# A change to a kernel

A Trainium2 kernel in Tile for eight cores. Each change is traced through the code before it is run; then its result is given, and at the end why.

## The inputs

From the reference program:

~~~python
D_MODEL = 1024
BATCH = 1
SEQ = 1024
DEPTH = 1
N_META = 16
CHUNK = 64
HG_HEADS = 4
HG_DK = 128
HG_DV = 128
GDN_HEADS = 4
GDN_DK = 128
GDN_DV = 128
CONV_W = 4
HG_WIDTH = HG_HEADS * HG_DK
GDN_WIDTH = GDN_HEADS * GDN_DV
D_MIX = HG_WIDTH + GDN_WIDTH
IN_COLS = 4 * HG_WIDTH + 4 * GDN_WIDTH + 2 * GDN_HEADS
EPS = 1e-6
kernel_name = "hymba_hgrn2_gated_deltanet_layer"
_drawn_inputs = setup_float32
def setup_float32(seed: int = 0) -> dict:
    key = jax.random.key(0)
    ks = jax.random.split(key, 14)
    f32 = jnp.float32
    x = jax.random.normal(ks[0], (BATCH, SEQ, D_MODEL), f32)
    meta_tokens = jax.random.normal(ks[1], (N_META, D_MODEL), f32)
    norm_w = 1.0 + 0.02 * jax.random.normal(ks[2], (DEPTH, D_MODEL), f32)
    w_in = jax.random.normal(ks[3], (DEPTH, D_MODEL, IN_COLS), f32) * D_MODEL ** -0.5
    conv_w = jax.random.normal(ks[4], (DEPTH, CONV_W, 3 * GDN_WIDTH), f32) * CONV_W ** -0.5
    hg_lb_logits = 0.5 * jax.random.normal(ks[5], (DEPTH + 1, HG_WIDTH), f32)
    hg_norm_w = 1.0 + 0.02 * jax.random.normal(ks[6], (DEPTH, HG_DV), f32)
    gdn_A_log = jnp.log(jax.random.uniform(ks[7], (DEPTH, GDN_HEADS), f32, 1.0, 16.0))
    dt = jnp.exp(jax.random.uniform(ks[8], (DEPTH, GDN_HEADS), f32, jnp.log(0.001), jnp.log(0.1)))
    gdn_dt_bias = dt + jnp.log(-jnp.expm1(-dt))
    gdn_norm_w = 1.0 + 0.02 * jax.random.normal(ks[9], (DEPTH, GDN_DV), f32)
    w_out = jax.random.normal(ks[10], (DEPTH, D_MIX, D_MODEL), f32) * D_MIX ** -0.5
    final_norm_w = 1.0 + 0.02 * jax.random.normal(ks[11], (D_MODEL,), f32)
    return {"x": x, "meta_tokens": meta_tokens, "norm_w": norm_w, "w_in": w_in, "conv_w": conv_w,
            "hg_lb_logits": hg_lb_logits, "hg_norm_w": hg_norm_w, "gdn_A_log": gdn_A_log,
            "gdn_dt_bias": gdn_dt_bias, "gdn_norm_w": gdn_norm_w, "w_out": w_out,
            "final_norm_w": final_norm_w}
def setup_float32(seed=0):
    import zlib
    import numpy as np
    out = dict(_drawn_inputs(seed))
    spreads = {}
    factors = {'norm_w': 3.43, 'hg_norm_w': 7.387, 'gdn_norm_w': 7.229, 'final_norm_w': 2.829}
    for name, (base, spread) in spreads.items():
        noise = np.random.default_rng([zlib.crc32(name.encode()), seed]).standard_normal(out[name].shape)
        drawn = base * np.exp(spread * noise) if base else spread * noise
        out[name] = __import__('jax').numpy.asarray(drawn.astype(out[name].dtype))
    for name, factor in factors.items():
        out[name] = (out[name] * factor).astype(out[name].dtype)
    return out
def setup_inputs():
    return {k: jnp.asarray(v).astype(jnp.bfloat16) for k, v in setup_float32(0).items()}
~~~

## The kernel

This version passes the check below. Parts that the changes do not touch are left out, as marked.

~~~python
import numpy as np
from concourse import mybir, bass
from concourse.libnrt import PhysicalAddress, get_dma_mask_from_physical, logical_to_physical_core_id
ACT = mybir.ActivationFunctionType
ALU = mybir.AluOpType
BF = mybir.dt.bfloat16
F32 = mybir.dt.float32
U16 = mybir.dt.uint16
NEG = -30000.0
SET_SILU = "silu_and_others"
SET_LNEXP = "natural_log_exp_and_others"
SET_EXP = "exp_and_others"
T = 528
NT = 264
EPS = 1e-6
def input_shard_spec():
    return {}
def _rank_target(arm, rank):
    l = arm.logical
    t = logical_to_physical_core_id(l - l % 8 + rank, arm.node_id_4)
    pa = PhysicalAddress.from_phys(t, node_id=arm.node_id_4)
    return pa.pnc, pa.rid, get_dma_mask_from_physical(arm.pa.phys, t)
# ... lines 23 to 55 left out
def kernel(tc, ins, outs):
    with tc.manual_schedule():
        _kernel(tc, ins, outs)
def _kernel(tc, ins, outs):
    nc = tc.nc
    out = outs[0]
    V, S, G, PE, SP = nc.vector, nc.scalar, nc.gpsimd, nc.tensor, nc.sync
# ... lines 63 to 67 left out
    with ExitStack() as es:
# ... lines 69 to 72 left out
        def sb(name, shape, dt=BF):
            return P1.tile(shape, dt, name=name)
        def psb(name):
            return psP.tile([128, 512], F32, name=name, tag="b")
        def ps(name, shape=(128, 512), dt=F32):
            return psM.tile(list(shape), dt, name=name, tag="m")
        cw = cb_np.shape[1]
        CB = sb("CB", [128, cw])
        CF = sb("CF", [128, 24], F32)
        def C(k):
            o, n = off[k]
            return CB[:, o:o + n]
        ident = C("ident")
# ... lines 86 to 98 left out
        S.dma_start(out=CB[:, 0:n0], in_=cb_d[:, 0:n0])
        S.dma_start(out=xp[16:32, :], in_=x[0, 496:512, :])
# ... lines 101 to 107 left out
        wraw = {}
        def load_w(name, base, t=None):
            if t is None:
                t = sb("w_" + name, [128, 8, 128])
            wraw[name] = t
            SP.dma_start(out=t[:, :, 0:128], in_=w_in[0, :, bass.ds(j128 + base, 128)].rearrange("(k p) c -> p k c", p=128))
        def load_x(i):
            SP.dma_start(out=xt[i][:], in_=x[0, bass.ds(half * 512 + 128 * i, 128), :])
# ... lines 116 to 152 left out
        AT = sb("AT", [128, 4, 128])
        gout = sb("gout", [128, 7, 1024])
        LV = (1, 2, 4, 8, 16, 32, 64)
# ... lines 156 to 163 left out
        def eps_rsqrt(o, ssq, n, parts):
            t = P2.tile([128, 1], F32, name="rs_t", tag="rs_t")
            S.activation(t[0:parts], ssq, ACT.Ln, scale=1.0 / n, bias=epst[0:parts])
            S.activation(o, t[0:parts], ACT.Exp, scale=-0.5)
# ... lines 168 to 171 left out
        def conv_diag(nm, eng):
            g = {"gq": 0, "gk": 1, "gv": 2}[nm]
            for tap in range(4):
                c = 3 * tap + g
                eng.tensor_scalar(dg[nm, tap][:], ident, cvw[:, c:c + 1], 1.0, op0=ALU.mult, op1=ALU.mult)
# ... lines 177 to 182 left out
        RB = sb("RB", [128, T], F32)
# ... lines 184 to 186 left out
        def x_sq(i):
            xx, n = (xp, 32) if i == 0 else (xt[i - 1], 128)
            S.activation(scrA[0:n], xx[:], ACT.Square, accum_out=ssq[0:n, i:i + 1])
        def x_rs(a, b):
            t = P2.tile([128, 5], F32, name="rs_x", tag="rs_x")
            S.activation(t[:, a:b], ssq[:, a:b], ACT.Ln, scale=1.0 / 1024, bias=epst[:])
            S.activation(rs[:, a:b], t[:, a:b], ACT.Exp, scale=-0.5)
        def x_split(a, b):
            V.tensor_copy(rsb[:, 0, a:b], rs[:, a:b])
            V.tensor_tensor(rsb[:, 1, a:b], rs[:, a:b], rsb[:, 0, a:b], op=ALU.subtract)
        def x_rb(h):
            p = rbp[h] = ps("rb%d" % h)
            parts = [(0, 0, 32, selm[:]), (16, 1, 128, ident), (144, 2, 128, ident[:, 0:120])] if h == 0 else \
                [(0, 2, 128, ident[:, 120:128]), (8, 3, 128, ident), (136, 4, 128, ident)]
            for o, c, k, r in parts:
                n = r.shape[-1]
                for i in range(2):
                    PE.matmul(p[:, o:o + n], lhsT=rsb[0:k, i, c:c + 1].to_broadcast([k, 128]), rhs=r, start=(i == 0), stop=(i == 1), skip_group_check=True)
            if h == 0:
                for i in range(2):
                    PE.matmul(p[0:16, 300:301], lhsT=selm[:], rhs=rsb[0:32, i, 0:1], start=(i == 0), stop=(i == 1), skip_group_check=True)
        def x_rbc(h):
            S.copy(RB[:, h * NT:(h + 1) * NT], rbp[h][:, 0:NT])
            if h == 0:
                S.copy(rst[0:16, 4:5], rbp[0][0:16, 300:301])
        def x_tr(i):
            if i < 4:
                pt = ps("pt%d" % i, (128, 8, 128), BF)
                for k in range(8):
                    PE.transpose(pt[:, k, :], xt[i][:, k * 128:(k + 1) * 128], ident)
            else:
                pt = ps("ptp", (128, 8, 16), F32)
                for k in range(8):
                    PE.matmul(pt[:, k, :], lhsT=xp[0:32, k * 128:(k + 1) * 128], rhs=selm[:], start=True, stop=True)
            uts[i] = pt
        def x_ev(i):
            o, n = (16 + 128 * i, 128) if i < 4 else (0, 16)
            V.tensor_tensor(uT[:, :, o:o + n], uts[i][:], nwb[:].unsqueeze(2).to_broadcast([128, 8, n]), op=ALU.mult)
        def proj_half(w, p, h):
            for k in range(8):
                PE.matmul(p, lhsT=w[:, k, 0:128], rhs=uT[:, k, h * NT:(h + 1) * NT], start=(k == 0), stop=(k == 7))
        pjs = {}
        def proj_raw_pe(nm, h):
            pjs[nm, h] = ps("pj_%s%d" % (nm, h), (128, NT))
            proj_half(wraw[nm], pjs[nm, h][:], h)
        def raw_evac(nm, h):
            V.tensor_tensor(raw[nm][:, 3 + h * NT:3 + (h + 1) * NT], pjs[nm, h][:], RB[:, h * NT:(h + 1) * NT], op=ALU.mult)
        def proj_raw(nm, h):
            proj_raw_pe(nm, h)
            raw_evac(nm, h)
        cvT = {nm: sb(nm + "T", [128, T]) for nm in ("gk", "gq", "gv")}
        def conv_half(nm, h):
            pcv = ps("cv_%s%d" % (nm, h), (128, NT))
            for tap in range(4):
                PE.matmul(pcv[:], lhsT=dg[nm, tap][:], rhs=raw[nm][:, h * NT + tap:h * NT + tap + NT], start=(tap == 0), stop=(tap == 3))
            S.activation(cvT[nm][:, h * NT:(h + 1) * NT], pcv[:], ACT.Silu)
        cq = sb("cq", [128, T], F32)
        def conv_v(h, taps=range(4), E=None):
            E = E or V
            o = cq[:, h * NT:(h + 1) * NT]
            for tap in taps:
                i = raw["gq"][:, h * NT + tap:h * NT + tap + NT]
                w = cvw[:, 3 * tap:3 * tap + 1]
                if tap == 0:
                    E.tensor_scalar(o, i, w, 1.0, op0=ALU.mult, op1=ALU.mult)
                else:
                    E.scalar_tensor_tensor(o, i, w, o, op0=ALU.mult, op1=ALU.add)
        def silu_q(h):
            S.activation(cvT["gq"][:, h * NT:(h + 1) * NT], cq[:, h * NT:(h + 1) * NT], ACT.Silu)
        def warm(n):
            pw_ = ps("pwarm")
            for _ in range(n):
                PE.matmul(pw_[:], lhsT=wz[:, 0:128], rhs=wz[:], start=True, stop=True)
# ... lines 260 to 266 left out
        kdB = sb("kdB", [128, 5, 128])
        ukv = sb("ukv", [128, 5, 256])
        uw = sb("uw", [128, 5, 256])
        KinT = sb("KinT", [128, 5, 128])
        ZX = {b: sb("ZX%d" % b, [128, 128]) for b in (1, 2, 4, 8)}
        WXs = sb("WXs", [128, 2, 128])
        def dummy(t, n, w=512):
            for _ in range(n):
                PE.matmul(t[:, 0:w], lhsT=wz[:, 0:128], rhs=wz[:, 0:w], start=True, stop=True)
# ... lines 276 to 283 left out
        pn = ps("pn", (128, 8), BF)
        PE.transpose(pn[:], prn[:], ident[0:8, 0:8])
        V.tensor_copy(nwb[:], pn[:])
        V.tensor_copy(mcol[:].unsqueeze(2), CF[0:32, 0:24].rearrange("p (a r) -> p a r", a=3)[:, 1:2, bass.ds(vp, 1)])
        V.tensor_scalar(selm[:], C("sel")[0:32, :], mcol[:], None, op0=ALU.mult)
        x_tr(0)
        x_tr(4)
# ... lines 291 to 297 left out
        proj_raw_pe("gk", 0)
        pp = psb("pp")[:, 0:29].bitcast(BF)
        PE.transpose(pp, prm[:], ident[0:58, 0:58])
        x_tr(3)
        V.tensor_copy(pc[:], pp)
        V.tensor_copy(cvw[:].unsqueeze(2), pc[:, 0:48].rearrange("p (a h) -> p a h", h=4)[:, :, bass.ds(jv, 1)])
        conv_diag("gk", G)
        conv_diag("gq", G)
        for t in (vh, Am, kdB, ukv, uw, KinT):
            G.memset(t[:, 4, :], 0.0)
        for b in (1, 2, 4, 8):
# ... lines 309 to 329 left out
        def pv_mm(c):
            o, n = chunks[c]
            bnk, col = (c // 2, 130 * (c % 2)) if c < 4 else (0, 260)
            for k in range(8):
                PE.matmul(pvt[bnk][:, col:col + 130], lhsT=uT[:, k, o:o + 128], rhs=wvab[:, k, :], start=(k == 0), stop=(k == 7))
        chunks = [(16 + 128 * c, 128) for c in range(4)] + [(0, 16)]
        conv_half("gq", 1)
        pv_mm(4)
# ... lines 338 to 354 left out
        SP.dma_start(out=fnw[:], in_=ins["final_norm_w"][:].unsqueeze(0).to_broadcast([128, 1024]))
        kT, qT, vgT = cvT["gk"], cvT["gq"], cvT["gv"]
        sqk = sb("sqk", [128, T])
        sqq = sb("sqq", [128, T])
        V.tensor_tensor(sqk[:], kT[:], kT[:], op=ALU.mult)
        V.tensor_tensor(sqq[:], qT[:], qT[:], op=ALU.mult)
        S.preload_act_table_set(SET_LNEXP)
# ... lines 362 to 365 left out
        for c in range(4):
            pv_mm(c)
        pst = ps("pst")
        for c, (o, n) in enumerate(chunks):
            PE.matmul(pst[:, c:c + 1], lhsT=sqk[:, o:o + 128], rhs=C("ones")[:, 0:1], start=True, stop=True)
            PE.matmul(pst[:, 5 + c:6 + c], lhsT=sqq[:, o:o + 128], rhs=C("ones")[:, 0:1], start=True, stop=True)
        PE.matmul(pst[:, 16:32], lhsT=kT[:, 0:128], rhs=kT[:, 0:16], start=True, stop=True)
        aexp = sb("aexp", [128, 4], F32)
        e1 = sb("e1", [128, 2, 5], F32)
# ... lines 375 to 380 left out
        YI = [[psb("Y00"), psb("Y01")], None]
        def act1(o, i, fn, **k3):
            def go():
                S.activation(o, i, fn, **k3)
            return go
        hold = {}
        def f_k():
            S.activation(kf[:], fE[:], ACT.Exp, scale=-1.0, bias=lbt[:, 3:4])
            def post():
                V.tensor_scalar(kf[:, 0:16], kf[:, 0:16], m128, None, op0=ALU.mult)
                G.tensor_copy(kh[:], kf[:])
            return [post]
        f_e = act1(fE[:], fE[:], ACT.Exp)
        f_l = act1(fE[:], fE[:], ACT.Ln, bias=1.0)
        def conv_gv(h):
            pcv = ps("cv_gv%d" % h, (128, NT))
            for tap in range(4):
                PE.matmul(pcv[:], lhsT=dg["gv", tap][:], rhs=raw["gv"][:, h * NT + tap:h * NT + tap + NT], start=(tap == 0), stop=(tap == 3))
            hold["cv", h] = pcv
            return None
        def gv_t(h):
            def go():
                o = gvE[:, h * NT:(h + 1) * NT]
                S.activation(o, hold["cv", h][:], ACT.Tanh, scale=0.5)
                return [lambda: V.scalar_tensor_tensor(vgT[:, h * NT:(h + 1) * NT], o, 1.0, hold["cv", h][:], op0=ALU.add, op1=ALU.mult)]
            return go
        def proj_unit(nm, h):
            p = ps("pj_%s%d" % (nm, h), (128, NT))
            proj_half(wraw[nm], p[:], h)
            return p
        for c in range(2):
            PE.matmul(YI[0][0][:, 128 * c:128 * c + 128], lhsT=kT[:, chunks[c][0]:chunks[c][0] + 128], rhs=kT[:, chunks[c][0]:chunks[c][0] + 128], start=True, stop=True)
        pf0 = proj_unit("f", 0)
        pf1 = ps("pj_f1", (128, NT))
        for k in range(4):
            PE.matmul(pf1[:], lhsT=wraw["f"][:, k, 0:128], rhs=uT[:, k, NT:T], start=(k == 0), stop=False)
        pvm = [p[:, 0:260].rearrange("p (c n) -> p c n", n=130) for p in pvt]
        for c in range(5):
            n = chunks[c][1]
            src = pvm[c // 2][:, c % 2, 128:130] if c < 4 else pvt[0][0:16, 388:390]
            V.scalar_tensor_tensor(adt[0:n, :, c:c + 1].rearrange("p a c -> p (a c)"), src, rst[0:n, c:c + 1], dtm[0:n, :, 0], op0=ALU.mult, op1=ALU.add)
# ... lines 422 to 424 left out
        naex = sb("naex", [128, 5], F32)
        V.tensor_scalar(naex[:], aexp[:, bass.ds(jv, 1)].to_broadcast([128, 5]), -1.0, None, op0=ALU.mult)
        V.tensor_scalar(naex[:, 4:5], naex[:, 4:5], m16, None, op0=ALU.mult)
        S.activation(l1[:], e1[:], ACT.Ln, bias=1.0)
        V.tensor_scalar(st[:, 0:4], pst[:, 0:4], EPS, None, op0=ALU.add)
        V.tensor_scalar(st[0:16, 4:5], pst[0:16, 4:5], EPS, None, op0=ALU.add)
        V.tensor_scalar(st[:, 5:9], pst[:, 5:9], EPS, 128.0, op0=ALU.add, op1=ALU.mult)
        V.tensor_scalar(st[0:16, 9:10], pst[0:16, 9:10], EPS, 128.0, op0=ALU.add, op1=ALU.mult)
        S.activation(lnr[:], st[:], ACT.Ln)
        for c in (4, 0, 1, 2, 3):
            if c < 4:
                S.activation(vh[:, c, :], pvm[c // 2][:, c % 2, 0:128], ACT.Copy, scale=rst[:, c:c + 1])
            else:
                S.activation(vh[0:16, 4, :], pvt[0][0:16, 260:388], ACT.Copy, scale=rst[0:16, 4:5])
        gz = sb("gz", [128, 5], F32)
        gzs = sb("gzs", [128, 2, 5])
# ... lines 441 to 451 left out
        V.scalar_tensor_tensor(bst, lnr[:, 0:5], -0.5, lnb, op0=ALU.mult, op1=ALU.add)
        V.tensor_scalar(lbt[:, 3:4], lbt[:, 2:3], -1.0, None, op0=ALU.mult)
        for i in range(2):
            PE.matmul(pst[:, 32:37], lhsT=C("tri"), rhs=gzs[:, i, :], start=(i == 0), stop=(i == 1))
        for i in range(2):
            PE.matmul(pst[:, 37:42], lhsT=C("ones"), rhs=gzs[:, i, :], start=(i == 0), stop=(i == 1))
        for k in range(4, 8):
            PE.matmul(pf1[:], lhsT=wraw["f"][:, k, 0:128], rhs=uT[:, k, NT:T], start=False, stop=(k == 7))
        YI[1] = [psb("Y10"), psb("Y11")]
        for c in range(2, 4):
            PE.matmul(YI[1][0][:, 128 * (c - 2):128 * (c - 2) + 128], lhsT=kT[:, chunks[c][0]:chunks[c][0] + 128], rhs=kT[:, chunks[c][0]:chunks[c][0] + 128], start=True, stop=True)
        pjs["gv", 0] = ps("pj_gv0", (128, NT))
        gam, gl = pst[:, 32:37], pst[:, 37:42]
        spl = sb("spl", [128, 2, 2, 5])
        V.scalar_tensor_tensor(wsk, lnr[:, 0:5], -0.5, gam, op0=ALU.mult, op1=ALU.subtract)
# ... lines 467 to 469 left out
        V.tensor_tensor(bst, bst, gam, op=ALU.add)
        V.tensor_tensor(fE[:, NT:T], pf1[:], RB[:, NT:T], op=ALU.mult)
        V.tensor_scalar(fE[:], fE[:], 43.0, None, op0=ALU.min)
        gvE = sb("gvE", [128, T], F32)
        V.tensor_tensor(exin[:, 0, :], gl, wsk, op=ALU.add)
        V.tensor_copy(exin[:, 2, :], gl)
        V.tensor_scalar(lnb, lnb, -0.6931471805599453, None, op0=ALU.add)
        def YB(g, a):
            return {0: (0, 0), 128: (1, 0), 256: (1, 256), 384: (0, 256)}[a]
        def YW(c, a):
            b, o = YB(c // 2, a)
            o += 128 * (c % 2)
            return YI[c // 2][b][:, o:o + 128]
        def YG(g, a):
            b, o = YB(g, a)
            return YI[g][b][:, o:o + 256].rearrange("p (c n) -> p c n", n=128)
        def expo_r(p, r, c, start, stop):
            for i in range(2):
                PE.matmul(p, lhsT=spl[:, i, r, c:c + 1].to_broadcast([128, 128]), rhs=ident[:, 0:p.shape[-1]], start=start and i == 0, stop=stop and i == 1, skip_group_check=True)
        dec = sb("dec", [128, 5, 128], F32)
        kw = dict(start=False, stop=True, skip_group_check=True)
        for c in range(4):
            PE.matmul(YW(c, 256), lhsT=ident, rhs=ident, start=(c % 2 == 0), stop=True, skip_group_check=True)
            PE.matmul(YW(c, 384), lhsT=ident, rhs=C("nstrict"), start=False, stop=False, skip_group_check=True)
        for c in range(4):
            expo_r(YW(c, 384), 0, c, False, True)
# ... lines 496 to 501 left out
        S.activation(exo[:], exin[:, 0:4, :], ACT.Exp)
        ckd, ckb, egl, beta = (exo[:, i, :] for i in range(4))
        WT = [P1.tile([128, 2, 128], BF, name="WT%d" % g) for g in range(2)]
        XT = [P1.tile([128, 2, 128], BF, name="XT%d" % g) for g in range(2)]
        def blk(t, b, odd):
            return t.rearrange("p c (m h n) -> p c m h n", h=2, n=b)[:, :, :, odd, :]
        def mkb(b, odd, m=2):
            v = C("inv%d" % b).rearrange("p (m h n) -> p m h n", h=2, n=b)[:, :, odd, :]
            return v.unsqueeze(1).to_broadcast([128, m, 64 // b, b])
        for g in range(2):
# ... lines 512 to 514 left out
            for i in range(2):
                c = a + i
                PE.matmul(YW(c, 128), lhsT=Am[:, c, :], rhs=ident, **kw)
            for i in range(2):
                c = a + i
                PE.matmul(YW(c, 0), lhsT=ident, rhs=Am[:, c, :], start=(i == 0), stop=True, skip_group_check=True)
            S.copy(WT[g][:], YG(g, 128))
            G.tensor_copy(XT[g][:], ident.unsqueeze(1).to_broadcast([128, 2, 128]))
        f_l()
        fk_post = f_k()[0]
        raw_evac("gv", 0)
        V.tensor_scalar(exo[:, 1::2, 4:5], exo[:, 1::2, 4:5], m16, None, op0=ALU.mult)
        def inv_evac(g, b):
            a = 2 * g
            if b > 1:
                V.tensor_tensor(blk(Zt[b][:, a:a + 2, :], b, 0), blk(YG(g, 0), b, 0), mkb(b, 0), op=ALU.mult)
                if b < 64:
                    S.copy(WT[g][:], YG(g, 128))
                S.copy(blk(XT[g][:], b // 2, 1), blk(YG(g, 256), b // 2, 1))
        def inv_mm(g, b):
            for i in range(2):
                c = 2 * g + i
                Z = Zt[b][:, c, :]
                if b < 64:
                    ze = Z.rearrange("p (m h n) -> p m h n", h=2, n=b)[:, :, 0, :]
                    oe = YW(c, 0).rearrange("p (m h n) -> p m h n", h=2, n=b)[:, :, 0, :]
                    PE.matmul(oe, lhsT=WT[g][:, i, :], rhs=ze, **kw)
            for i in range(2):
                c = 2 * g + i
                Z = Zt[b][:, c, :]
                if b < 32:
                    PE.matmul(YW(c, 128), lhsT=Z, rhs=WT[g][:, i, :], **kw)
                xo = XT[g][:, i, :].rearrange("p (m h n) -> p m h n", h=2, n=b)[:, :, 1, :]
                oo = YW(c, 256).rearrange("p (m h n) -> p m h n", h=2, n=b)[:, :, 1, :]
                PE.matmul(oo, lhsT=Z, rhs=xo, **kw)
        qg = sb("qg", [128, 4, 128])
        qkd = sb("qkd", [128, 4, 128])
        eq = sb("eq", [128, 4, 128])
        dec2 = sb("dec2", [128, 4, 128], F32)
        def bc(col, n, a, b):
            return col[0:n, a:b].unsqueeze(2).to_broadcast([n, b - a, 128])
        idg = sb("idg", [128, 4, 128])
        def f_pqk():
            hold["pqk"] = ps("pqk", (128, 4, 128))
            for c in range(4):
                o = chunks[c][0]
                PE.matmul(hold["pqk"][:, c, :], lhsT=kT[:, o:o + 128], rhs=qT[:, o:o + 128], start=True, stop=True)
        def f_pd2():
            p = hold["pd2"] = ps("pd2", (128, 4, 128))
            for c in range(4):
                expo_r(p[:, c, :], 1, c, c == 0, False)
            return [lambda: S.activation(eq[:], p[:], ACT.Exp)]
        def f_pd2m():
            p = hold["pd2"]
            for c in range(4):
                for i in range(2):
                    PE.matmul(p[:, c, :], lhsT=ident, rhs=spl[:, i, 0, c:c + 1].to_broadcast([128, 128]), start=False, stop=False, skip_group_check=True)
                PE.matmul(p[:, c, :], lhsT=ident, rhs=C("nincl"), **kw)
            def post():
                S.activation(dec2[:], p[:], ACT.Exp)
                G.tensor_tensor(qg[:], eq[:], qT[:, 16:T].rearrange("p (c n) -> p c n", n=128), op=ALU.mult)
            return [post]
        def qkd_go():
            V.tensor_tensor(qkd[:], hold["pqk"][:], dec2[:], op=ALU.mult)
        def f_pk():
            p = hold["pk"] = ps("pk", (128, 4, 2, 128), BF)
            for c in range(4):
                o = chunks[c][0]
                PE.transpose(p[:, c, 0, :], kT[:, o:o + 128], ident)
                PE.transpose(p[:, c, 1, :], vgT[:, o:o + 128], ident)
            return [lambda: V.tensor_tensor(ukv[:, 0:4, 0:128], p[:, :, 1, :], bc(beta, 128, 0, 4), op=ALU.mult),
                    lambda: V.tensor_tensor(ukv[:, 0:4, 128:256], p[:, :, 0, :], bc(ckb, 128, 0, 4), op=ALU.mult),
                    lambda: V.tensor_tensor(kdB[:, 0:4, :], p[:, :, 0, :], bc(ckd, 128, 0, 4), op=ALU.mult)]
        def px_a():
            p = hold["px"] = pst[:, 128:512]
            expo_r(p[:, 48:64], 0, 4, True, False)
            PE.matmul(p[:, 48:64], lhsT=ident, rhs=C("nstrict")[:, 0:16], **kw)
            def post():
                S.activation(dec[0:16, 4, 0:16], p[0:16, 48:64], ACT.Exp, bias=exin[0:16, 1, 4:5])
            def post2():
                V.tensor_tensor(Am[0:16, 4, 0:16], pst[0:16, 16:32], dec[0:16, 4, 0:16], op=ALU.mult)
                V.tensor_tensor(ZX[1][0:16, 0:16], Am[0:16, 4, 0:16], C("inv1")[0:16, 0:16], op=ALU.mult)
            return [post, post2]
        def px_b():
            p = hold["px"]
            PE.matmul(p[:, 16:32], lhsT=Am[:, 4, :], rhs=ident[:, 0:16], start=True, stop=True, skip_group_check=True)
            PE.matmul(p[:, 0:16], lhsT=ident, rhs=Am[:, 4, 0:16], **kw)
            PE.matmul(p[:, 32:48], lhsT=ident, rhs=ident[:, 0:16], **kw)
            return [wxs_go]
        def wxs_go():
            V.tensor_copy(WXs[0:16, :, 0:16], pst[0:16, 144:176].rearrange("p (a n) -> p a n", a=2))
        def px_level(b):
            def go():
                p = hold["px"]
                if b < 8:
                    PE.matmul(p[:, 0:16], lhsT=WXs[:, 0, :], rhs=ZX[b][:, 0:16], **kw)
                PE.matmul(p[:, 16:48], lhsT=ZX[b][:], rhs=WXs[:, :, 0:16], **kw)
                def post():
                    if b < 8:
                        V.tensor_tensor(ZX[2 * b][0:16, 0:16], p[0:16, 0:16], C("inv%d" % (2 * b))[0:16, 0:16], op=ALU.mult)
                    wxs_go()
                return [post]
            return go
        def px_t():
            PE.matmul(pst[:, 256:384], lhsT=kT[:, 0:128], rhs=ident, **kw)
            PE.matmul(pst[:, 384:512], lhsT=vgT[:, 0:128], rhs=ident, **kw)
            def post():
                V.tensor_tensor(kdB[0:16, 4, :], pst[0:16, 256:384], ckd[0:16, 4:5].to_broadcast([16, 128]), op=ALU.mult)
                V.tensor_tensor(ukv[0:16, 4, 0:128], pst[0:16, 384:512], beta[0:16, 4:5].to_broadcast([16, 128]), op=ALU.mult)
            return [post]
        def px_u():
            p = hold["px"]
            PE.matmul(p[:, 128:256], lhsT=WXs[:, 1, :], rhs=ukv[:, 4, 0:128], start=True, stop=True)
            return [lambda: V.tensor_copy(uw[0:16, 4, 0:128], p[0:16, 128:256])]
        Gc = sb("Gc", [128, T], F32)
        Gm = Gc[:, 16:T]
        Eiq = sb("Eiq", [128, 512])
        Qin = sb("Qin", [128, 512])
        Dk = sb("Dk", [128, T], F32)
        Eik = sb("Eik", [128, T])
        Kin = sb("Kin", [128, T])
        Dl = {b: sb("Dl%d" % b, [128, 512], F32) for b in (64, 32, 16)}
        El = {b: sb("El%d" % b, [128, 512]) for b in (64, 32, 16)}
        X = {b: sb("X%d" % b, [128, 512]) for b in (64, 32, 16)}
        Dd = sb("Dd", [128, 512], F32)
        Edq = sb("Edq", [128, 512])
        Edk = sb("Edk", [128, 512])
        Qd = sb("Qd", [128, 512])
        Kd = sb("Kd", [128, 512])
        cdec = sb("cdec", [128, 4], F32)
        cc = sb("cc", [128, 4], F32)
        def vw(t, b):
            return t.rearrange("p (c n) -> p c n", n=b)
        def hb(t, b):
            return t.rearrange("p (c h n) -> p c h n", h=2, n=b)
        def hg_scan():
            V.tensor_tensor_scan(Gc[:, 0:272], smask[:, 0:272], lf[:, 0:272], 0.0, op0=ALU.mult, op1=ALU.add)
        def hg_scan2():
            V.tensor_tensor_scan(Gc[:, 272:T], smask[:, 272:T], lf[:, 272:T], 0.0, op0=ALU.mult, op1=ALU.add)
            G.tensor_tensor(vw(Dk[:, 16:T], 128), vw(Gm, 128)[:, :, 127:128].to_broadcast([128, 4, 128]), vw(Gm, 128), op=ALU.subtract)
            G.tensor_tensor(Dk[:, 0:16], Gc[:, 15:16].to_broadcast([128, 16]), Gc[:, 0:16], op=ALU.subtract)
        def hg_d():
            for b in (64, 32, 16):
                g4, d4 = hb(Gm, b), hb(Dl[b][:], b)
                ref = g4[:, :, 0, b - 1:b].to_broadcast([128, 512 // (2 * b), b])
                G.tensor_tensor(d4[:, :, 0, :], ref, g4[:, :, 0, :], op=ALU.subtract)
                G.tensor_tensor(d4[:, :, 1, :], g4[:, :, 1, :], ref, op=ALU.subtract)
            G.tensor_tensor(vw(Dd[:], 16), vw(Gm, 16), vw(Gm, 16)[:, :, 7:8].to_broadcast([128, 32, 16]), op=ALU.subtract)
        def hg_dd():
            V.tensor_scalar(Dd[:], Dd[:], 60.0, -60.0, op0=ALU.min, op1=ALU.max)
        def hg_eiq():
            S.activation(Eiq[:], Gm, ACT.Exp)
        def hg_eik():
            S.activation(Eik[:], Dk[:], ACT.Exp)
            return [lambda: G.tensor_tensor(Kin[:], Eik[:], kh[:], op=ALU.mult)]
        def hg_dq():
            S.activation(Edq[:], Dd[:], ACT.Exp)
            return [lambda: G.tensor_tensor(Qd[:], Edq[:], qh[:, 16:T], op=ALU.mult)]
        def hg_dk():
            S.activation(Edk[:], Dd[:], ACT.Exp, scale=-1.0)
            return [lambda: G.tensor_tensor(Kd[:], Edk[:], kh[:, 16:T], op=ALU.mult)]
        def hg_x(b, h, eng):
            x4, e4 = hb(X[b][:], b), hb(El[b][:], b)
            eng.tensor_tensor(x4[:, :, h, :], e4[:, :, h, :], hb((kh if h == 0 else qh)[:, 16:T], b)[:, :, h, :], op=ALU.mult)
        def hg_kt():
            pkt = ps("pkt", (128, 5, 128), BF)
            for c, (o, n) in enumerate(chunks):
                PE.transpose(pkt[:, c, :], Kin[:, o:o + 128], ident)
            def post():
                S.copy(KinT[:, 0:4, :], pkt[:, 0:4, :])
                S.copy(KinT[0:16, 4, :], pkt[0:16, 4, :])
            return [post]
        def idg_go():
            S.activation(cdec[:], vw(Gm, 128)[:, :, 127:128].rearrange("p c n -> p (c n)"), ACT.Exp)
            G.tensor_copy(cc[:, 1:2], cdec[:, 0:1])
            G.tensor_tensor(cc[:, 2:3], cc[:, 1:2], cdec[:, 1:2], op=ALU.mult)
            G.tensor_tensor(cc[:, 3:4], cc[:, 2:3], cdec[:, 2:3], op=ALU.mult)
        zs = {nm: sb(nm + "_s", [128, T]) for nm in ("zg", "zh", "q")}
        def half_unit(nm, h, part, eng):
            def go():
                if part == 0:
                    hold[nm, h] = (psb("pj_%s%d" % (nm, h))[:, 0:NT] if nm == "zh" or (nm == "zg" and h == 1) else ps("pj_%s%d" % (nm, h), (128, NT)))
                p, w = hold[nm, h], wraw[nm]
                for k in range(4 * part, 4 * part + 4):
                    PE.matmul(p[:], lhsT=w[:, k, 0:128], rhs=uT[:, k, h * NT:(h + 1) * NT], start=(k == 0), stop=(k == 7))
                if part == 1:
                    dst = zs[nm][:, h * NT:(h + 1) * NT]
                    def post():
                        V.tensor_tensor(dst, p[:], RB[:, h * NT:(h + 1) * NT], op=ALU.mult)
                    return [post]
            return go
        zE = {"q": fE, "zg": sb("zgE", [128, T], F32), "zh": sb("zhE", [128, T], F32)}
        zsg = {nm: sb(nm + "S", [128, 512]) for nm in ("zg", "zh")}
        def z_t(nm):
            def go():
                a = 0 if nm == "q" else 16
                S.activation(zE[nm][:, a:T], zs[nm][:, a:T], ACT.Tanh, scale=0.5)
                o = qh[:] if nm == "q" else zsg[nm][:]
                return [lambda: V.scalar_tensor_tensor(o, zE[nm][:, a:T], 1.0, zs[nm][:, a:T], op0=ALU.add, op1=ALU.mult)]
            return go
        sched = {}
        def slot(k, fs):
            for f in fs:
                d = 2
                if isinstance(f, tuple):
                    f, d = f
                for i, r in enumerate(f() or ()):
                    sched.setdefault(k + d + i, []).append(r)
        def run_pend(k):
            for r in sched.pop(k, ()):
                r()
        stsend = sb("stsend", [128, 2, 128])
        SHf = sb("SHf", [128, 4, 128], F32)
        SHb = sb("SHb", [128, 4, 128])
        def hu(nm, h, part):
            return half_unit(nm, h, part, V)
        def hg_r():
            hold["pR"] = ps("pR", (128, 4, 128))
            PE.matmul(pst[:, 384:512], lhsT=KinT[:, 4, :], rhs=vh[:, 4, :], start=True, stop=True)
            for c in range(4):
                PE.matmul(hold["pR"][:, c, :], lhsT=KinT[:, c, :], rhs=vh[:, c, :], start=True, stop=True)
            def post():
                V.tensor_copy(SHf[:, 0, :], pst[:, 384:512])
                S.copy(SHb[:, 0, :], SHf[:, 0, :])
                hg_s(0)
            return [post]
        def hg_s(c):
            dst = SHf[:, c + 1, :] if c < 3 else stsend[:, 0, :]
            V.scalar_tensor_tensor(dst, SHf[:, c, :], cdec[:, c:c + 1], hold["pR"][:, c, :], op0=ALU.mult, op1=ALU.add)
            if c < 3:
                S.copy(SHb[:, c + 1, :], SHf[:, c + 1, :])
        def gvh(part):
            def go():
                if part == 0:
                    pjs["gv", 1] = ps("pj_gv1", (128, NT))
                for k in range(4 * part, 4 * part + 4):
                    PE.matmul(pjs["gv", 1][:], lhsT=wraw["gv"][:, k, 0:128], rhs=uT[:, k, NT:T], start=(k == 0), stop=(k == 7))
                if part == 1:
                    return [lambda: raw_evac("gv", 1)]
            return go
        QH = sb("QH", [128, 512])
        def go_load():
            S.preload_act_table_set(SET_EXP)
        def qin_go():
            G.tensor_tensor(Qin[:], Eiq[:], qh[:, 16:T], op=ALU.mult)
            hg_x(64, 1, G)
            hg_x(32, 1, G)
        def qh_go():
            for c in (1, 2, 3):
                V.tensor_scalar(QH[:, 128 * c:128 * c + 128], Qin[:, 128 * c:128 * c + 128], cc[:, c:c + 1], None, op0=ALU.mult)
        def el(b):
            return act1(El[b][:], Dl[b][:], ACT.Exp)
        def idg2(a):
            def go():
                for c in (a, a + 1):
                    V.tensor_scalar(idg[:, c, :], ident, egl[:, c:c + 1], None, op0=ALU.mult)
            return go
        def lf_go():
            S.activation(lf[:], kf[:], ACT.Ln, scale=-(1.0 - 1e-7), bias=1.0)
        Q = [
            [lambda: conv_gv(0), (px_a, 2), fk_post, gvh(0)], [lf_go, gvh(1), hg_scan],
            [hu("q", 0, 0), go_load, hg_scan2], [hu("q", 0, 1), (gv_t(0), 1), lambda: [hg_d]],
            [lambda: conv_gv(1), (px_b, 1), idg2(0)], [hu("q", 1, 0), (px_t, 1), (px_level(1), 1), el(64)],
            [(f_pd2, 1), (gv_t(1), 1), hg_eiq], [hu("q", 1, 1), (px_level(2), 1), (hg_eik, 1)],
            [(f_pd2m, 1), (px_level(4), 1)], [(f_pk, 1), el(32)],
            [hu("zg", 0, 0), (px_level(8), 1), (z_t("q"), 1), lambda: [hg_x0]], [(hg_kt, 1), idg2(2), idg_go],
            [hu("zg", 0, 1), lambda: [qin_go]], [f_pqk],
        ]
        def hg_x0():
            hg_x(64, 0, G)
            hg_x(32, 0, G)
        rounds = [(g, b) for b in LV for g in range(2)]
        inv_evac(*rounds[0])
        for k_, (g, b) in enumerate(rounds):
            if k_ < 13:
                inv_evac(*rounds[k_ + 1])
            inv_mm(g, b)
            run_pend(k_)
            slot(k_, Q[k_])
        for g in range(2):
            S.copy(blk(XT[g][:], 64, 1), blk(YG(g, 256), 64, 1))
        while sched:
            run_pend(min(sched))
        PT = sb("PT", [128, 4, 128])
        Qe = sb("Qe", [128, 4, 128])
        PP1 = sb("PP1", [128, 128])
        SG = sb("SG", [128, 4, 128])
        puws = []
        for g in range(2):
            puw = psb("puw%d" % g)[:].rearrange("p (i n) -> p i n", i=2)
            puws.append(puw)
            for i in range(2):
                PE.matmul(puw[:, i, :], lhsT=XT[g][:, i, :], rhs=ukv[:, 2 * g + i, :], start=True, stop=True)
        pwt = psb("pwt")
        def pt_go(a):
            V.tensor_tensor(PT[:, a:a + 2, :], idg[:, a:a + 2, :], pwt[:, 128 * a:128 * a + 256].rearrange("p (i n) -> p i n", n=128), op=ALU.subtract)
        def pt_pe(a):
            for i in (a, a + 1):
                PE.matmul(pwt[:, 128 * i:128 * i + 128], lhsT=uw[:, i, 128:256], rhs=kdB[:, i, :], start=True, stop=True)
        px_u_post = px_u()
        hg_r_post = hg_r()
        V.tensor_copy(uw[:, 0:2, 128:256], puws[0][:, :, 128:256])
        S.copy(uw[:, 2:4, 128:256], puws[1][:, :, 128:256])
        px_u_post[0]()
        pt_pe(0)
        pt_pe(2)
        PE.matmul(pst[:, 256:384], lhsT=kdB[:, 4, :], rhs=uw[:, 4, 0:128], start=True, stop=True)
        hu("zg", 1, 0)()
        V.tensor_copy(uw[:, 0:2, 0:128], puws[0][:, :, 0:128])
        S.copy(uw[:, 2:4, 0:128], puws[1][:, :, 0:128])
        pt_go(0)
        V.tensor_copy(SG[:, 0, :], pst[:, 256:384])
        pt_go(2)
        qkd_go()
        hg_dd()
        el(16)()
        dq = hg_dq()
        dk = hg_dk()
        dq[0]()
        dk[0]()
        PPs = {1: PP1}
        def qe(a):
            V.tensor_tensor(Qe[:, a:a + 2, :], qg[:, a:a + 2, :], pwq[:, 128 * a:128 * a + 256].rearrange("p (i n) -> p i n", n=128), op=ALU.subtract)
        def qe_pe(a):
            for i in range(2):
                PE.matmul(pwq[:, 128 * (a + i):128 * (a + i) + 128], lhsT=uw[:, a + i, 128:256], rhs=qkd[:, a + i, :], start=True, stop=True)
        for c in range(4):
            pcc = ps("pcc%d" % c, (128, 2, 128))
            PE.matmul(pcc[:, 0, :], lhsT=kdB[:, c, :], rhs=uw[:, c, 0:128], start=True, stop=False)
            PE.matmul(pcc[:, 0, :], lhsT=PT[:, c, :], rhs=SG[:, c, :], start=False, stop=True)
            if c == 0:
                PE.matmul(pcc[:, 1, :], lhsT=kdB[:, 0, :], rhs=uw[:, 0, 128:256], start=True, stop=True)
            if c == 1:
                zg1_post = hu("zg", 1, 1)()[0]
            if c == 2:
                hu("zh", 0, 0)()
            if c == 3:
                zh0_post = hu("zh", 0, 1)()[0]
            V.tensor_copy(SG[:, c + 1, :] if c < 3 else stsend[:, 1, :], pcc[:, 0, :])
            if c == 0:
                V.tensor_tensor(PP1[:], idg[:, 0, :], pcc[:, 1, :], op=ALU.subtract)
                hg_r_post[0]()
            if c == 1:
                hg_s(1)
                hg_s(2)
            if c == 2:
                hg_s(3)
        zg1_post()
        qh_go()
        stall = sb("stall", [128, 8, 256])
        with tc.collective(replica_groups=group8, shared_outs=[stall[:]], sems=1) as col:
            (recv,) = col.sems
            inc = col.remote_dma_broadcast_einops(stall[:], stsend[:].rearrange("p a b -> p (a b)"), remote_sem=recv, repeat="R p f -> S p R f")
            col.wait_inc(recv, inc, acquire=[stall[:]])
        im1 = sb("im1", [128, 1], F32)
        V.tensor_scalar(im1[:], m128, -1.0, 1.0, op0=ALU.mult, op1=ALU.add)
        pwq = psb("pwq")
        def pp_go(c):
            pps = ps("pps%d" % c)
            PPs[c + 1] = sb("PP%d" % (c + 1), [128, 128])
            PE.matmul(pps[:, 0:128], lhsT=PT[:, c, :], rhs=PPs[c][:], start=True, stop=True)
            S.copy(PPs[c + 1][:], pps[:, 0:128])
        qe_pe(0)
        qe_pe(2)
        pp_go(1)
        hu("zh", 1, 0)()
        pp_go(2)
        zh1_post = hu("zh", 1, 1)()[0]
        zg_post = z_t("zg")()
        hg_x(16, 0, V)
        hg_x(16, 1, V)
        qe(0)
        qe(2)
        zh0_post()
        zh1_post()
        zh_post = z_t("zh")()
        QQ = sb("QQ", [128, 4, 128])
        pA = ps("pA", (128, 4, 128))
        for c in range(4):
            o = 128 * c
            PE.matmul(pA[:, c, :], lhsT=Kd[:, o:o + 128], rhs=Qd[:, o:o + 128], start=True, stop=True)
        for b in (64, 32, 16):
# ... lines 897 to 900 left out
        um = C("upper").bitcast(U16).unsqueeze(1).to_broadcast([128, 4, 128])
        pqq = ps("pqq", (128, 3, 128))
        for c in (1, 2, 3):
            PE.matmul(pqq[:, c - 1, :], lhsT=PPs[c][:], rhs=Qe[:, c, :], start=True, stop=True)
        S.copy(QQ[:, 1:4, :], pqq[:])
        S.preload_act_table_set(SET_LNEXP)
        Sin = sb("Sin", [128, 256])
        zg_post[0]()
        V.copy_predicated(AT[:], um, pA[:])
        V.tensor_scalar(Sin[:], stall[:, bass.ds(jv * 2, 1), :].rearrange("p o f -> p (o f)"), im1[:], None, op0=ALU.mult)
        zh, zg = zsg["zh"], zsg["zg"]
        pog = ps("pog")
        poh = ps("poh")
        for c in range(4):
            sl = slice(128 * c, 128 * c + 128)
            PE.matmul(pog[:, sl], lhsT=uw[:, c, 0:128], rhs=qkd[:, c, :], start=(c == 0), stop=False, skip_group_check=True)
            PE.matmul(pog[:, sl], lhsT=SG[:, c, :], rhs=Qe[:, c, :], **kw)
        for c in range(4):
            sl = slice(128 * c, 128 * c + 128)
            PE.matmul(poh[:, sl], lhsT=SHb[:, c, :], rhs=Qin[:, sl], start=(c == 0), stop=False, skip_group_check=True)
            PE.matmul(poh[:, sl], lhsT=vh[:, c, :], rhs=AT[:, c, :], **kw)
        zh_post[0]()
        for c in range(4):
            sl = slice(128 * c, 128 * c + 128)
            PE.matmul(poh[:, sl], lhsT=Sin[:, 0:128], rhs=(QH if c else Qin)[:, sl], **kw)
        for c in range(4):
            sl = slice(128 * c, 128 * c + 128)
# ... lines 928 to 930 left out
        pout = [psb("pout0"), psb("pout1")]
        pm = ps("pm", (128, 2, 4))
        sqs = [sb("sq%d" % hh, [128, 512]) for hh in range(2)]
        t1s = [sb("t1%d" % hh, [128, 512]) for hh in range(2)]
# ... lines 935 to 937 left out
        def t_go(hh):
            V.scalar_tensor_tensor(t1s[hh][:], po[hh][:], pc[:, 56 + hh:57 + hh], (zh, zg)[hh][:], op0=ALU.mult, op1=ALU.mult)
        def sq_go(hh):
            S.activation(sqs[hh][:], po[hh][:], ACT.Square)
# ... lines 942 to 945 left out
        for hh in (1, 0):
            dummy(pout[0], 2)
            for c in range(4):
                PE.matmul(pm[:, hh, c:c + 1], lhsT=sqs[hh][:, 128 * c:128 * c + 128], rhs=C("ones")[:, 0:1], start=True, stop=True)
            S.activation(lms[hh][:], pm[:, hh, :], ACT.Ln, scale=(0.25, 1.0)[hh] / 128, bias=epst[:])
            S.activation(rrs[hh][:], lms[hh][:], ACT.Exp, scale=-0.5)
        for hh in (1, 0):
            pr = psb("pr%d" % hh)
            for c in range(4):
                PE.matmul(pr[:, 128 * c:128 * c + 128], lhsT=rrs[hh][:, c:c + 1].to_broadcast([128, 128]), rhs=ident, start=True, stop=True)
            V.tensor_tensor(ysend[:, hh, :], t1s[hh][:], pr[:], op=ALU.mult)
        with tc.collective(replica_groups=group8, shared_outs=[yall[:, 0], yall[:, 1]], sems=2) as col:
# ... lines 958 to 961 left out
        for n in range(2):
            PE.matmul(pout[n][:], lhsT=ident, rhs=xr[:, n * 512:(n + 1) * 512], start=True, stop=False)
        for hh in (1, 0):
            for n in range(2):
# ... lines 966 to 973 left out
        for n in range(2):
# ... lines 975 to 977 left out
            if n == 0:
                V.tensor_scalar(rsf[:, 0:1], ssq2[:, 0:1], 1.0 / 1024, EPS, op0=ALU.mult, op1=ALU.add)
        S.activation(rsf[:, 1:2], ssq2[:, 1:2], ACT.Ln, scale=1.0 / 1024, bias=rsf[:, 0:1])
        S.activation(rsf[:, 2:3], rsf[:, 1:2], ACT.Exp, scale=-0.5)
        yo = xt[2]
        NP = 4
        W = 1024 // NP
        for n in range(NP):
            sl = slice(W * n, W * n + W)
            if n % 2 == 0:
                V.tensor_scalar(yo[:, sl], hfn[:, sl], rsf[:, 2:3], None, op0=ALU.mult)
            else:
                S.activation(yo[:, sl], hfn[:, sl], ACT.Copy, scale=rsf[:, 2:3])
        with tc.collective(replica_groups=group8, shared_outs=[gout[:]], sems=NP) as col:
            for arm in tc.SwitchCoreId([mybir.EngineType.Pool], n=512):
# ... lines 993 to 1009 left out
~~~

## The check

Each version is built for the chip and then run in the instruction-level simulator with its race detector on. The run must end, and the outputs must be finite and agree with the reference within bounds. A version can fail by a data race, a semaphore race, a deadlock, NaN or inf, wrong values, a read of memory that it has not written, or a refusal by the build. The simulator fills memory that was never written with NaN and refuses most reads of bytes that still belong to an earlier tile. Tile gives a tile its slot at its first write; tiles of one tag take their slots in the order in which the code first writes them, while other ready work may be reordered; a deadlock over slots is found when the kernel is built.

## Change 1, to the kernel above

~~~diff
--- before.py
+++ after.py
@@ -559,6 +559,9 @@
             for c in range(4):
                 o = chunks[c][0]
                 PE.matmul(hold["pqk"][:, c, :], lhsT=kT[:, o:o + 128], rhs=qT[:, o:o + 128], start=True, stop=True)
+            return [qkd_go]
+        def qkd_go():
+            V.tensor_tensor(qkd[:], hold["pqk"][:], dec2[:], op=ALU.mult)
         def f_pd2():
             p = hold["pd2"] = ps("pd2", (128, 4, 128))
             for c in range(4):
@@ -574,17 +577,17 @@
                 S.activation(dec2[:], p[:], ACT.Exp)
                 G.tensor_tensor(qg[:], eq[:], qT[:, 16:T].rearrange("p (c n) -> p c n", n=128), op=ALU.mult)
             return [post]
-        def qkd_go():
-            V.tensor_tensor(qkd[:], hold["pqk"][:], dec2[:], op=ALU.mult)
-        def f_pk():
-            p = hold["pk"] = ps("pk", (128, 4, 2, 128), BF)
+        def f_pkk():
+            p = ps("pkk", (128, 4, 128), BF)
             for c in range(4):
-                o = chunks[c][0]
-                PE.transpose(p[:, c, 0, :], kT[:, o:o + 128], ident)
-                PE.transpose(p[:, c, 1, :], vgT[:, o:o + 128], ident)
-            return [lambda: V.tensor_tensor(ukv[:, 0:4, 0:128], p[:, :, 1, :], bc(beta, 128, 0, 4), op=ALU.mult),
-                    lambda: V.tensor_tensor(ukv[:, 0:4, 128:256], p[:, :, 0, :], bc(ckb, 128, 0, 4), op=ALU.mult),
-                    lambda: V.tensor_tensor(kdB[:, 0:4, :], p[:, :, 0, :], bc(ckd, 128, 0, 4), op=ALU.mult)]
+                PE.transpose(p[:, c, :], kT[:, chunks[c][0]:chunks[c][0] + 128], ident)
+            return [lambda: V.tensor_tensor(ukv[:, 0:4, 128:256], p[:], bc(ckb, 128, 0, 4), op=ALU.mult),
+                    lambda: V.tensor_tensor(kdB[:, 0:4, :], p[:], bc(ckd, 128, 0, 4), op=ALU.mult)]
+        def f_pkv():
+            p = ps("pkv", (128, 4, 128), BF)
+            for c in range(4):
+                PE.transpose(p[:, c, :], vgT[:, chunks[c][0]:chunks[c][0] + 128], ident)
+            return [lambda: V.tensor_tensor(ukv[:, 0:4, 0:128], p[:], bc(beta, 128, 0, 4), op=ALU.mult)]
         def px_a():
             p = hold["px"] = pst[:, 128:512]
             expo_r(p[:, 48:64], 0, 4, True, False)
@@ -625,7 +628,7 @@
         def px_u():
             p = hold["px"]
             PE.matmul(p[:, 128:256], lhsT=WXs[:, 1, :], rhs=ukv[:, 4, 0:128], start=True, stop=True)
-            return [lambda: V.tensor_copy(uw[0:16, 4, 0:128], p[0:16, 128:256])]
+            return [lambda: S.copy(uw[0:16, 4, 0:128], p[0:16, 128:256])]
         Gc = sb("Gc", [128, T], F32)
         Gm = Gc[:, 16:T]
         Eiq = sb("Eiq", [128, 512])
@@ -734,7 +737,7 @@
             for c in range(4):
                 PE.matmul(hold["pR"][:, c, :], lhsT=KinT[:, c, :], rhs=vh[:, c, :], start=True, stop=True)
             def post():
-                V.tensor_copy(SHf[:, 0, :], pst[:, 384:512])
+                S.copy(SHf[:, 0, :], pst[:, 384:512])
                 S.copy(SHb[:, 0, :], SHf[:, 0, :])
                 hg_s(0)
             return [post]
@@ -761,7 +764,7 @@
             hg_x(32, 1, G)
         def qh_go():
             for c in (1, 2, 3):
-                V.tensor_scalar(QH[:, 128 * c:128 * c + 128], Qin[:, 128 * c:128 * c + 128], cc[:, c:c + 1], None, op0=ALU.mult)
+                S.activation(QH[:, 128 * c:128 * c + 128], Qin[:, 128 * c:128 * c + 128], ACT.Copy, scale=cc[:, c:c + 1])
         def el(b):
             return act1(El[b][:], Dl[b][:], ACT.Exp)
         def idg2(a):
@@ -775,10 +778,10 @@
             [lambda: conv_gv(0), (px_a, 2), fk_post, gvh(0)], [lf_go, gvh(1), hg_scan],
             [hu("q", 0, 0), go_load, hg_scan2], [hu("q", 0, 1), (gv_t(0), 1), lambda: [hg_d]],
             [lambda: conv_gv(1), (px_b, 1), idg2(0)], [hu("q", 1, 0), (px_t, 1), (px_level(1), 1), el(64)],
-            [(f_pd2, 1), (gv_t(1), 1), hg_eiq], [hu("q", 1, 1), (px_level(2), 1), (hg_eik, 1)],
-            [(f_pd2m, 1), (px_level(4), 1)], [(f_pk, 1), el(32)],
-            [hu("zg", 0, 0), (px_level(8), 1), (z_t("q"), 1), lambda: [hg_x0]], [(hg_kt, 1), idg2(2), idg_go],
-            [hu("zg", 0, 1), lambda: [qin_go]], [f_pqk],
+            [(f_pkk, 1), (gv_t(1), 1), hg_eiq], [hu("q", 1, 1), (px_level(2), 1), (hg_eik, 1)],
+            [(f_pd2, 1), (px_level(4), 1)], [(f_pkv, 1), (px_level(8), 1), idg2(2)],
+            [(f_pd2m, 1), (z_t("q"), 1), el(32), lambda: [hg_x0]], [hu("zg", 0, 0), hg_dd],
+            [(f_pqk, 1), idg_go, lambda: [qin_go]], [(hu("zg", 0, 1), 1), el(16)],
         ]
         def hg_x0():
             hg_x(64, 0, G)
@@ -812,22 +815,21 @@
             for i in (a, a + 1):
                 PE.matmul(pwt[:, 128 * i:128 * i + 128], lhsT=uw[:, i, 128:256], rhs=kdB[:, i, :], start=True, stop=True)
         px_u_post = px_u()
-        hg_r_post = hg_r()
         V.tensor_copy(uw[:, 0:2, 128:256], puws[0][:, :, 128:256])
         S.copy(uw[:, 2:4, 128:256], puws[1][:, :, 128:256])
+        kt_post = hg_kt()[0]
         px_u_post[0]()
+        kt_post()
         pt_pe(0)
         pt_pe(2)
         PE.matmul(pst[:, 256:384], lhsT=kdB[:, 4, :], rhs=uw[:, 4, 0:128], start=True, stop=True)
+        hg_r_post = hg_r()
         hu("zg", 1, 0)()
         V.tensor_copy(uw[:, 0:2, 0:128], puws[0][:, :, 0:128])
         S.copy(uw[:, 2:4, 0:128], puws[1][:, :, 0:128])
         pt_go(0)
-        V.tensor_copy(SG[:, 0, :], pst[:, 256:384])
+        S.copy(SG[:, 0, :], pst[:, 256:384])
         pt_go(2)
-        qkd_go()
-        hg_dd()
-        el(16)()
         dq = hg_dq()
         dk = hg_dk()
         dq[0]()
@@ -859,8 +861,8 @@
                 hg_s(2)
             if c == 2:
                 hg_s(3)
+        qh_go()
         zg1_post()
-        qh_go()
         stall = sb("stall", [128, 8, 256])
         with tc.collective(replica_groups=group8, shared_outs=[stall[:]], sems=1) as col:
             (recv,) = col.sems
~~~

### Trace

**Step 1, hunk by hunk.**
- a: `f_pqk` now returns `[qkd_go]`, and `qkd_go` is defined beside it. Touches `pqk`, `dec2`, `qkd`.
- b: `f_pk` (one bf16 [128,4,2,128] tile) becomes `f_pkk` and `f_pkv` (each [128,4,128] bf16, tag "m"). Same targets: `ukv`, `kdB`.
- c: the `px_u` post, the `SHf[:, 0]` copy, `qh_go` and the `SG[:, 0]` copy move from `V` to `S`.
- d: `Q` is reordered. `hg_kt` leaves it; `hg_dd` and `el(16)` enter it.
- e: after the loop, `hg_kt` and its post come in, `hg_r` moves later, and `qkd_go`, `hg_dd`, `el(16)` go away.
- f: `qh_go` comes before `zg1_post`.

**Step 2, names and row count.** `qkd_go` is looked up when `f_pqk` runs, after both definitions. `Q` holds two entries on each of seven lines, so 14, and `rounds` is 7 × 2 = 14. `Q[13]` exists. No printed line still calls `f_pk` or reads `hold["pk"]`.

**Step 3, is every "m" slot available in the new order?** The pool's size is in the left-out lines. Its need can still be compared with that of the passing order. `run_pend(k)` runs before `slot(k, ...)`, so frees precede allocations.
- k=0: `pst`, `cv_gv0`, `pj_gv1` are live.
- k=2: `pj_q0` joins, making four. This is unchanged code.
- k=3: `raw_evac("gv", 1)` ends `pj_gv1`.
- k=4: the `gv_t(0)` post ends `cv_gv0`; `cv_gv1` comes.
- k=5: the `pj_q0` post runs; `pj_q1` comes. Live: `pst`, `cv_gv1`, `pj_q1`.
- k=6: `pkk` comes, four live. The old order had `pd2` at this place, also four.
- k=7: the `gv_t(1)` post ends `cv_gv1`; the first `pkk` post runs.
- k=8: the second `pkk` post ends it; `pd2` comes. Live: `pst`, `pj_q1`, `pd2`.
- k=9: the `pj_q1` post ends that tile; `pkv` comes. Three live.
- k=10: the `pkv` post ends it.
- k=11: the `pd2` post ends it; `pj_zg0` comes.
- k=12: `pqk` comes. Three live.
- k=13: `qkd_go` ends `pqk`.
- k=14 in the drain: the `pj_zg0` post.

The peak remains four, as at the unchanged k=2, so the loop asks for no more slots than before.

**Step 4, slots after the loop.** `pkt` is first written with only `pst` live, and its post is issued before `pR`. Then `pst`, `pR`, `pcc0` are live. At c=0 `hg_r_post[0]()` makes the last read of `pst` and `hg_s(0)` reads `pR`. `pcc1` is at most the fourth tile, with `pcc0`'s reads issued already. `pR` ends at `hg_s(3)` with c=2. No reader of an old tile stands behind a first write that needs its slot. For tag "b", `zg1_post` still precedes `pwq`, so that order is unaltered.

**Step 5, do the moved readers find their data?**
- `f_pkk` at k=6 reads `kT` and later `ckb`, `ckd`, all made before the loop.
- `f_pkv` at k=9 reads from both halves of `vgT`. The second half is written by the `gv_t(1)` post: issued at k=6 with delay 1, run at k=7.
- `qkd_go` at k=13 reads `dec2`, written by the `f_pd2m` post at k=11.
- `z_t("q")` at k=10 reads `zs["q"]`, whose halves come at k=5 and k=9 (7 + 2). Its post writes `qh` at k=11.
- `hg_x0` runs at k=12 and needs `El[64]` (k=5) and `El[32]` (k=10).
- `qin_go` runs at 14 and needs `Eiq` (k=6) and `qh` (k=11).
- `hg_dd` at k=11 and `el(16)` at k=13 follow `hg_d`, run at k=5. `hg_dq` still follows `hg_dd`.

Each read has its writer earlier in code order, under the same name, so the dependency tracking orders it.

**Step 6, the px chain.** Do the earlier levels still finish first? `px_level(2)` is at k=7, its post at 8; `px_level(4)` at 8, its post at 9; `px_level(8)` at 9, its post at 10. `run_pend(9)` writes `ZX[8]` and `WXs` before `slot(9)` reads them.

Could accumulation in `pst` be broken? The last `start=True` there is `p[:, 16:32]` in `px_b` at k=4. The Trainium skill's PSUM page says such a matmul clears bits over the whole bank, and later matmuls without the flag overwrite clear columns and add on set ones. Nothing between k=4 and k=9 sends another `start=True` to `pst`; `px_t` uses `kw`. The sums of columns 0:48 stay whole.

**Step 7, `pd2` accumulation.** `f_pd2` at k=8 starts the bank once, with `c == 0`. `eq` is read in `run_pend(9)`, then `f_pd2m` adds at k=10. `pkv` between them is a separate tile, hence a separate bank. The bf16 transposes clear only their own bank's bits.

**Step 8, `hg_kt` against `hg_r`.** `hg_kt` reads `Kin`, whose post runs at k=8. `kt_post()` writes `KinT[:, 0:4, :]` and `KinT[0:16, 4, :]`; the other rows of chunk 4 hold zeros from `G.memset(t[:, 4, :], 0.0)`. `hg_r` is called after `kt_post()`, so its matmuls read the new values. Were it before, stale bytes would be read; the printed order puts it after.

**Step 9, `pst` columns at the end.** `px_u` writes 256:384 and the `px_u_post` copy reads it before the `kdB[:, 4, :]` matmul writes it again. `hg_r` then writes 384:512 with `start=True`. That clears bits, not data, so 256:384 remains for `S.copy(SG[:, 0, :], ...)`. Its columns are disjoint and both groups are single matmuls. The same-bank accesses of PE and `S` are tracked within one tile.

**Step 10, engine legality.** `S.copy` from PSUM to bf16 or fp32 SBUF is legal; ScalarE reads PSUM. `ACT.Copy` with a [128,1] fp32 `scale` appears already in the `vh` evacuation. Copy is in every table set, by the Trainium skill's ScalarE page. `qkd_go` and the `pkk`/`pkv` multiplications take one PSUM input each, the other from SBUF. A [128,4,128] bf16 tile is 1024 bytes, under the 2048-byte bank. `go_load` at k=2 selects the Exp set after `lf_go` at k=1; the moved `el(16)` uses Exp in that set.

**Step 11, can the engines block each other?** PE after the loop: `puw`, `px_u`, the `hg_kt` transposes, `pt_pe`, the `SG` matmul, `hg_r`. `S`: `uw`, the `px_u` copy, `KinT`. Each `S` operation needs only PE work issued before it, and `pt_pe` needs only copies issued before it. No cycle forms. `qh_go` reads `Qin` from the drain and `cc` from `idg_go` at k=12; `zg1_post` shares none of its buffers.

**Step 12, weighing.** No fault was found. The riskiest new access is `hg_r`'s read of `KinT` after `hg_kt` left the loop; `kt_post()` ahead of `hg_r_post = hg_r()` closes it. Next is the slot at k=6, where the count stays at four. No SBUF tile is added. The left-out lines hold the pool sizes, but the need does not grow. The forecast is a pass.

Verdict before the run: it passes the check (chance of passing: 91 in 100).

### Result

The version passed the check.

## Why change 1 passed

A near version read memory that it had not written, or went out of bounds:

~~~text
concourse.bass_interp.WorkerFailure: Worker process crashed during simulation: 1 (exit code 1), 2 (exit code 1), 3 (exit code 1), 4 (exit code 1), 5 (exit code 1), 6 (exit code 1), 7 (exit code 1), 8 (exit code 1)
Worker 1 raised RuntimeError: Attempt to read data for sbuf tensor KinT_235 (id: 78) accessed memory that's uninitialized
(The other workers' errors are in this exception's `raised`, and on stderr.)
~~~

From that version to this one:

~~~diff
--- before.py
+++ after.py
@@ -820,4 +820,5 @@
         kt_post = hg_kt()[0]
         px_u_post[0]()
+        kt_post()
         pt_pe(0)
         pt_pe(2)
@@ -829,5 +830,4 @@
         pt_go(0)
         S.copy(SG[:, 0, :], pst[:, 256:384])
-        kt_post()
         pt_go(2)
         dq = hg_dq()
~~~

The order of `KinT`'s writer and reader was easiest to break. `hg_kt` has left `Q`, and its copies into `KinT` run only when `kt_post()` is called. The one reader, `hg_r()`, uses `lhsT=KinT[:, 4, :]`, then `lhsT=KinT[:, c, :]` for c = 0 to 3. Here `kt_post()` follows `px_u_post[0]()`, ahead of `hg_r_post = hg_r()`. Tile tracks read-after-write from the order in which the code traces instructions, so the matmuls wait for the copies.

In the near version the same call stands after `S.copy(SG[:, 0, :], pst[:, 256:384])`, behind `hg_r()`. No earlier write of chunks 0 to 3 then exists to wait for. Chunk 4 holds zeros from `G.memset(t[:, 4, :], 0.0)`, but chunks 0 to 3 of `KinT` have no writer before `hg_r()` reads them. The message "sbuf tensor KinT_235 (id: 78) accessed memory that's uninitialized" fits that; it does not name the reader, which is likely the c = 0 matmul. The two hunks do nothing but move that call.

In the kernel before the change `(hg_kt, 1)` in `Q` at entry 11 ran the copies at 12, well before `hg_r()`. The deciding rule comes from the code order and the message.

The trace in hindsight. The forecast was right. Step 8 decided it, and step 12 ranked that access first.

Step 7 is false in "`eq` is read in `run_pend(9)`": `S.activation(eq[:], p[:], ACT.Exp)` reads `pd2` and writes `eq`. Step 8 is false in "stale bytes would be read": chunks 0 to 3 of `KinT` would be unwritten, which fits the near run's message.

The recounts hold: 14 entries, a peak of four live "m" tiles at k=2 and k=6, 1024 bytes per tile.

Steps 3 and 4 rested on a pool size left out, and step 10 on the unprinted type of `rst`. The pass settles slots, accumulation and values in the simulator; a chip run was not run.

To carry over. When a deferred evacuation is taken out of a scheduled loop and called by hand, check that the call which writes the tile stands before the call whose matmuls read it, chunk by chunk, since a memset may cover only one chunk.
